# A change to a kernel

A Trainium2 kernel in Tile. Each change is traced through the code before it is run; then its result is given, and at the end why.

## The inputs

From the reference program:

~~~python
D_MODEL = 1024
BATCH = 1
SEQ = 512
DEPTH = 2
GRID_W = 64
CTX_LEN = 256
ATTN_HEADS = 4
ATTN_HEAD_DIM = 64
ATTN_V_DIM = 2 * ATTN_HEAD_DIM
ATTN_WIDTH = ATTN_HEADS * ATTN_V_DIM
QK_WIDTH = ATTN_HEADS * 2 * ATTN_HEAD_DIM
POOL_WINDOWS = (2, 4, 8, 16)
POOL_WIDTH = D_MODEL // 4
POOL_GROUP = POOL_WIDTH // len(POOL_WINDOWS)
CONV_WIDTH = D_MODEL // 4
CONV_KERNEL = 31
CONV_PAD = CONV_KERNEL // 2
MIX_WIDTH = ATTN_WIDTH + POOL_WIDTH + CONV_WIDTH
IN_WIDTH = 2 * QK_WIDTH + ATTN_WIDTH + POOL_WIDTH + 2 * CONV_WIDTH
SPLITS = (QK_WIDTH, 2 * QK_WIDTH, 2 * QK_WIDTH + ATTN_WIDTH,
          2 * QK_WIDTH + ATTN_WIDTH + POOL_WIDTH,
          2 * QK_WIDTH + ATTN_WIDTH + POOL_WIDTH + CONV_WIDTH)
FFN_HIDDEN = ((8 * D_MODEL + 3 * 256 - 1) // (3 * 256)) * 256
ROPE_THETA = 10000.0
EPS = 1e-6
BLOCK_Q = 128
DEPTH_2 = 1
V_HEAD_DIM = 128
QK_NOPE_DIM = 128
QK_ROPE_DIM = 64
Q_LORA_RANK = 256
KV_LORA_RANK = 256
MLA_HEADS = D_MODEL // (2 * V_HEAD_DIM)
def setup_inputs(seed=0):
    out = dict(first_inputs(seed))
    for name, value in second_inputs(seed + 1).items():
        if name != "x":
            out[name + "_2"] = value
    return out
def setup_inputs(seed=0):
    import zlib
    import numpy as np
    out = dict(_drawn_inputs(seed))
    spreads = {}
    factors = {'b_mod': 3.061,
     'norm1_g': 8.0,
     'q_norm_g': 8.0,
     'k_norm_g': 8.0,
     'lambda_q1': 6.71,
     'lambda_k1': 8.0,
     'lambda_q2': 27.064,
     'lambda_k2': 2.846,
     'subln_g': 46.277,
     'pool_scale': 8.0,
     'conv_dw_b': 64.0,
     'conv_ln_g': 64.0,
     'conv_ln_b': 64.0,
     'norm2_g': 6.446,
     'ctx_2': 6.376,
     'c_ctx_2': 2.701,
     'b_mod_2': 2.929,
     'g_norm_mix_2': 4.187,
     'g_norm_ffn_2': 16.298,
     'g_q_norm_2': 24.841,
     'w_uq_2': 3.503,
     'g_kv_norm_2': 24.499,
     'lb_fwd_2': 8.0,
     'lb_bwd_2': 8.0,
     'g_hgrn_norm_2': 44.445}
    for name, (base, spread) in spreads.items():
        noise = np.random.default_rng([zlib.crc32(name.encode()), seed]).standard_normal(out[name].shape)
        drawn = base * np.exp(spread * noise) if base else spread * noise
        out[name] = __import__('jax').numpy.asarray(drawn.astype(out[name].dtype))
    for name, factor in factors.items():
        out[name] = (out[name] * factor).astype(out[name].dtype)
    return out
~~~

## The kernel

This version passes the check below. Parts that the changes do not touch are left out, as marked.

~~~python
import math
from contextlib import ExitStack
import numpy as np
import concourse.bass as bass
import concourse.tile as tile
from concourse import mybir
from concourse._compat import with_exitstack
F32 = mybir.dt.float32
F32R = mybir.dt.float32r
I32 = mybir.dt.int32
AF = mybir.ActivationFunctionType
ALU = mybir.AluOpType
# ... lines 13 to 15 left out
NX = 512
NCX = 256
NT = NX + NCX
KD = D // 128
FF = 2816
NJ = FF // 128
# ... lines 22 to 57 left out
def _shape_constants():
# ... lines 59 to 70 left out
    same = (pp[:, None] // 64) == (pp[None, :] // 64)
# ... lines 72 to 76 left out
    L = 256
# ... lines 78 to 92 left out
def layout(inp):
# ... lines 94 to 160 left out
    for l in range(3):
        o[f"w_out{l}"] = np.stack([_ktile(wo[l][:, s * 256:(s + 1) * 256]) for s in range(4)])
        g, u = up[l]
        o[f"w_up{l}"] = np.stack([
            _ktile(np.concatenate([g[:, j * 128:j * 128 + 128], u[:, j * 128:j * 128 + 128]], 1)) for j in range(NJ)])
        parts = []
        for j0, jn, cn in DOWN[l]:
            for s in range(D // cn):
                parts.append(_ktile(dn[l][j0 * 128:(j0 + jn) * 128, s * cn:(s + 1) * cn]))
# ... lines 170 to 176 left out
class Weights:
# ... lines 178 to 180 left out
    def _load(self, spec):
# ... lines 182 to 185 left out
        if kind == "mod":
            raws = []
            for s in halves:
                raw = k.p_raw.tile([128, hn], F32, tag="raw", name="raw")
                nc.sync.dma_start(out=raw, in_=ap[:, s])
                raws.append(raw)
# ... lines 192 to 195 left out
        for s in halves:
            raw = k.p_raw.tile([128, hn], F32, tag="raw", name="raw")
            nc.sync.dma_start(out=raw, in_=ap[:, s])
            for q in (slice(0, hn // 2), slice(hn // 2, hn)):
                h = hi[:, s][:, q]
                nc.scalar.copy(out=h, in_=raw[:, q])
                nc.gpsimd.tensor_tensor(out=lo[:, s][:, q], in0=raw[:, q], in1=h.bitcast(F32), op=ALU.subtract)
        return hi, lo
    def next(self, key):
        while self.done < min(len(self.specs), self.used + 1 + self.ahead):
            self.q.append(self._load(self.specs[self.done][1:]))
            self.done += 1
        assert self.specs[self.used][0] == key, (self.specs[self.used][0], key)
        self.used += 1
        return self.q.pop(0)
class K:
# ... lines 212 to 220 stand in the diff
        mm(ps, lhsT=lh, rhs=rl, start=False, stop=False)
        return mm(ps, lhsT=ll, rhs=rh, start=False, stop=stop)
    def order(self, ins, after):
        self.tc.add_manual_dep(
            ins.ins, after.ins.name,
            mybir.DependencyInfo(mybir.DependencyClass.NoSync, mybir.DependencyReason.DATA), reason="bank")
    def pv(self, name, i=None, n=1):
        o, w = PV_OFF[name]
        if i is None:
            return self.PV[:, o:o + w]
        return self.PV[:, o + i:o + i + n]
    def ps(self, shape, tag="pj"):
        return self.p_ps.tile(shape, F32, tag=tag, name=tag, bufs=2)
    def any_ps(self, shape, tags=("pj", "ap")):
        self.bank = (getattr(self, "bank", 0) + 1) % len(tags)
        return self.ps(shape, tags[self.bank])
    def s2(self, shape, name="s2t"):
        return self.p_ps.tile(shape, F32, tag="s2", name=name, bufs=2)
    def tmp(self, tag, shape):
        return self.p_tmp.tile(shape, F32, tag=tag, name=tag, bufs={"nm": 2, "sq": 2, "ev": 2}.get(tag, 1))
    def small(self, shape, name="smallt"):
        return self.p_small.tile(shape, F32, tag="small", name=name)
# ... lines 243 to 253 left out
    def colsum(self, ps, chunks):
        nc = self.nc
        last = None
        for t in range(ps.shape[1]):
            for i, c in enumerate(chunks):
                j = nc.tensor.matmul(ps[:, t, :], lhsT=c[:, t * 128:t * 128 + 128], rhs=self.ones, start=i == 0, stop=i == len(chunks) - 1)
                if last is not None and i == 0:
                    self.order(j, last)
                last = j
    def rstd_rows(self, chunks, n, scale, r=None, tag="ap"):
        nt = n // 128
        ps = self.ps([128, nt, 128], tag)
        self.colsum(ps, chunks)
        y = self.rsqrt(ps[:, :, 0], scale, nt)
        if r is None:
            r = self.ps([128, n], tag)
        for t in range(nt):
            self.nc.tensor.transpose(r[:, t * 128:t * 128 + 128], y[:, t:t + 1].to_broadcast([128, 128]), self.ident)
        return r
    def split(self, hi, lo, src, lo_eng=None):
        self.nc.scalar.copy(out=hi, in_=src)
# ... lines 275 to 278 left out
    def mod_slot(self, l, s, tag="pj"):
        nc = self.nc
        if (l, s) == (2, 0):
            self.cond("c_2", "c_ctx_2")
        raw = [r.rearrange("p (k n) -> p k n", k=4) for r in self.WM.next(("mod", l, s))]
        ps = self.ps([128, 256], tag)
        for k in range(KD):
            g = 32 * (k % 4)
            nc.tensor.matmul(ps[g:g + 32], lhsT=self.cond_t[:, k, :], rhs=raw[k // 4][:, k % 4, :],
                             start=k < 4, stop=k >= 4, tile_position=(0, g))
        ev = self.tmp("ev", [128, 256])
        def post():
            nc.scalar.copy(out=ev, in_=ps)
        def post2():
            pt = self.ps([128, 2, 128], tag)
            for i in range(2):
                nc.tensor.transpose(pt[:, i, :], ev[:, i * 128:i * 128 + 128], self.ident)
            m = self.MOD[l][:, 2 * s:2 * s + 2, :]
            nc.vector.tensor_reduce(out=m, in_=pt.rearrange("p c (j r) -> p c r j", j=4)[:, :, 0:2, :], axis=AX.X, op=ALU.add)
            bc = lambda ap: ap.unsqueeze(2).to_broadcast([128, 2, 2])
            nc.vector.tensor_tensor(out=m, in0=m, in1=bc(self.pv(f"b_mod{l}", 2 * s, 2)), op=ALU.add)
            q = s // 4
# ... lines 301 to 307 stand in the diff
        n = NX if seg == "x" else NCX
        p = self.p_hx if seg == "x" else self.p_hc
        return [(p.tile([128, n], F32R, tag="h" + seg + "h", name="hh"), p.tile([128, n], F32R, tag="h" + seg + "l", name="hl"))
                for _ in range(KD)]
    def sumsq(self, chunks, n):
        nc = self.nc
        acc = self.tmp("rt", [128, n])
        for i, x in enumerate(chunks):
            sq = self.tmp("sq", [128, n]) if i else acc
            nc.scalar.activation(out=sq, in_=x, func=AF.Square)
            if i:
                nc.vector.tensor_tensor(out=acc, in0=sq, in1=acc, op=ALU.add)
        return acc
    def row_rms(self, x, last):
        nc = self.nc
        sq = []
        for k in range(KD):
            sq.append(self.p_u.tile([128, 256], F32, tag="s", name="s", bufs=8))
            nc.scalar.activation(out=sq[k], in_=x[:, k, :], func=AF.Square)
            if 0 < k < KD - 2 and not last:
                nc.gpsimd.tensor_tensor(out=sq[0], in0=sq[0], in1=sq[k], op=ALU.add)
        return self.rstd_rows(sq if last else [sq[0]] + sq[KD - 2:], 256, 1.0 / D)
# ... lines 330 to 348 left out
    def first_norm(self, xc, xt):
# ... lines 350 to 353 left out
        for x, _, _, _, rc in segs:
            sq = []
# ... lines 356 to 376 left out
    def proj_tm(self, w, ps, h, tok, co, n, kn=KD):
# ... lines 378 to 385 left out
    def proj_tm_group(self, w, ps, hx, hc, g, co=0, n=256, kn=KD):
        self.proj_tm(w, ps, hc if g == 0 else hx, 0 if g == 0 else (g - 1) * 256, co, n, kn)
    def wv(self, key, kn=KD):
# ... lines 389 to 391 left out
        if self.dbg is not None and name in self.dbg:
# ... lines 393 to 445 left out
    def pool_dst(self, l):
        for u in self.up:
            self.nc.gpsimd.memset(u, 0.0)
        def dst(ct, c, n, p):
            o = c + 8 if (l == 0 and c < NCX) else (c + 24 if l == 0 else c - NCX + 8)
            self.nc.scalar.copy(out=self.up[ct][:, o:o + n], in_=p)
        return dst
    def cc(self, c):
        return c if self.CW == NX + NCX + PAD and c < NCX else (c + PAD if self.CW != NX else c - NCX)
    def pool_mix(self, pa, l, ct):
# ... lines 456 to 458 left out
        for L in ([NCX] if l == 0 else []) + [NX]:
            segs.append((L, self.up[ct][:, o:o + L + 16], self.up[ct][:, o + 8:o + 8 + L]))
            o += L + 16
        def means():
            for L, u, v in segs:
                s = [None] * 4
                prev, ln = u, L + 16
                for i in range(2 if ct == 0 else 4):
# ... lines 467 to 469 left out
                    ln -= st
                    add(t[r, 0:ln], prev[r, 0:ln], prev[r, st:st + ln])
# ... lines 472 to 486 left out
        def weights():
            pw = self.tmp("ev", [128, 128])
            nc.sync.dma_start(out=pw, in_=self.I["poolw"][l][:, 128 * ct:128 * ct + 128])
            for L, _, v in segs:
# ... lines 491 to 497 stand in the diff
        m, u = mix[6 + ct][:, 0:W], self.uc[ct]
        acc = mix[3][:, 0:W]
# ... lines 500 to 513 left out
    def conv_ln(self, pa, l, mix, c, L):
# ... lines 515 to 517 left out
        tmp = [self.uc[ct][:, c0:c0 + L] for ct in range(2)]
        def mean():
# ... lines 520 to 525 left out
        def norm():
            r = self.rstd_rows(tmp, L, 1.0 / 256, tag="pj")
            for ct in range(2):
                s = tmp[ct]
                nc.vector.scalar_tensor_tensor(out=m[ct], in0=m[ct], scalar=self.pv(f"lng{l}", ct), in1=r, op0=ALU.mult, op1=ALU.mult)
# ... lines 531 to 537 stand in the diff
        def post():
            for j in range(2):
                self.nc.scalar.copy(out=vs[j][:, 2 * g:2 * g + 2, :], in_=ps[:, :, j * 128:j * 128 + 128])
        return post
    def qk_item(self, w, g, hx, hc, post):
        ps = self.ps([128, 2, 256])
        self.proj_tm_group(w, ps, hx, hc, g)
        return post(g, ps)
    MODS_MIX = [(0, 8, 10, 2), (4, 8, 10, 4)]
    MODS_FFN = [[1] * 6 + [0] * (NJ - 6), [1] * 12 + [0] * (NJ - 12), [0] * NJ]
    SLOT = {"g": 0, "u": 1, "p": 2, "v0": 3, "q0": 4, "q1": 5, "v1": 6, "q2": 7, "q3": 8}
    def windows(self, l):
        gr = ("0", "1", "2") if l == 0 else ("1", "2")
        fm = lambda n: [(n, ct, g) for ct in "01" for g in gr]
        tm = lambda n: [(n, g) for g in "012"]
        taps = [("t", ct, j) for ct in "01" for j in range(0, TAPS, 4)]
        mod = lambda n: [("m",)] * n
        def merge(*ls):
            out = list(ls[0])
            for extra in ls[1:]:
                n, k, r = len(out), 0, []
                for i, it in enumerate(out):
                    r.append(it)
                    while k < len(extra) * (i + 1) // n:
                        r.append(extra[k])
# ... lines 563 to 566 left out
        nm = self.MODS_MIX[l]
        return [
            [it for n in "gu" for it in fm(n) if it[2] != "2"] + [it for n in "gu" for it in fm(n) if it[2] == "2"] + q0 + v0,
            merge(tm("q1") + fm("p"), taps[:7], mod(nm[0])),
            merge(tm("v1") + tm("q2"), taps[7:], mod(nm[1])),
            merge(tm("q3") + [("pool", 0), ("pool", 1)] + [("ln", g) for g in ((0, 1) if l == 0 else (1,))], mod(nm[2])),
            merge([("sp", int(g), k) for g in gr for k in (0, 1)], mod(nm[3])),
# ... lines 574 to 591 stand in the diff
            for t in range(2):
                nc.gpsimd.tensor_tensor(out=y4[:, t], in0=q4[:, t], in1=g4.unsqueeze(2).to_broadcast([128, 2, 2, 64]), op=ALU.mult)
        else:
            tt = slice(2 * g - 2, 2 * g)
            t2 = self.tmp("sq", [128, 8, 64])
            f = lambda x: x.rearrange("p (a c) d -> p a c d", c=2)
            cgt = cg[:, tt].rearrange("p t a d -> p (t a) d").unsqueeze(2)
            sgt = sg[:, tt].rearrange("p t a d -> p (t a) d").unsqueeze(2)
            nc.gpsimd.tensor_tensor(out=f(y), in0=f(qn), in1=cgt.to_broadcast([128, 4, 2, 64]), op=ALU.mult)
            for e in range(2):
                nc.vector.tensor_tensor(
                    out=f(t2)[:, :, :, e::2], in0=f(qn)[:, :, :, 1 - e::2],
                    in1=sgt[:, :, :, e::2].to_broadcast([128, 4, 2, 32]), op=ALU.mult)
            nc.gpsimd.tensor_tensor(out=y, in0=y, in1=t2, op=ALU.add)
    def qk_turn(self, l, g, y, qk):
        nc = self.nc
        y4 = y.rearrange("p (t a c) d -> p t a c d", t=2, a=2)
        a0 = 1 if (l == 1 and g == 0) else 0
        pt = self.ps([128, 2, 256])
        for a in range(a0, 2):
            for t in range(2):
                nc.tensor.transpose(pt[:, a, t * 128:t * 128 + 128], y4[:, t, a].rearrange("p c d -> p (c d)"), self.ident)
        cs = slice(g * 256, g * 256 + 256)
        self.split(qk[:, a0:2, 0, cs], qk[:, a0:2, 1, cs], pt[:, a0:2])
    def softmax_exp(self, pa, s, nk, ss, tag, scale=1.0):
# ... lines 617 to 621 left out
        e = pa.tile([128, NT], F32, tag=tag, name="e", bufs=2)
        nc.scalar.activation(out=e[:, 0:nk], in_=s[:, 0:nk], func=AF.Exp, bias=nm, scale=scale, accum_out=ss)
        return e
    def pv_product(self, pa, e, nk, v, o, after):
# ... lines 626 to 629 left out
        for j0 in range(0, nj, step):
# ... lines 631 to 633 left out
            at = pa.tile([128, 3, 128], F32, tag="at", name="at", bufs=2)
            nc.scalar.copy(out=at[:, 0:step], in_=pt)
# ... lines 636 to 673 left out
        on = pa.tile([128, 2, 128], F32, tag="on", name="on", bufs=2)
# ... lines 675 to 681 left out
        for hd in range(4):
# ... lines 683 to 709 left out
    def ffn(self, l, pf, hx, hc, xt, xc, then, at=None):
# ... lines 711 to 775 left out
    def pool(self, name, bufs=1, side=None):
        return self.tc.tile_pool(name=name, bufs=bufs, side=side, reuse_waits="tile")
    def layer(self, l):
# ... lines 779 to 782 left out
        with self.pool(f"a{l}") as pa:
            self.uc = [pa.tile([128, self.CW + 2 * PAD], F32, tag="uc", name="uc", bufs=2) for ct in range(2)]
            tables = self.qk_tables(pa, l)
            with self.pool(f"mix{l}") as pmix:
# ... lines 787 to 797 left out
                v, qk, ws = [], [], {}
# ... lines 799 to 812 left out
                def issue(it):
                    name = it[0]
                    if name in self.SLOT and name not in ws:
                        ws[name] = self.wv(("in", l, self.SLOT[name]))
                        if name[0] == "v":
                            v.extend(pa.tile([128, 6, 128], F32, tag="v", name="v", bufs=3) for _ in range(2))
                        if name[0] == "q":
                            qk.append(pa.tile([128, 2, 2, NT], F32R, tag="qk", name="qk", bufs=2))
                    w = ws.get(name)
                    if name in dsts:
                        return self.fm_item(w, int(it[1]), seg[it[2]], dsts[name])
                    if name[0] == "v":
                        return self.v_item(w, int(it[1]), hx, hc, v[-2:])
                    if name[0] == "q":
                        return self.qk_item(w, int(it[1]), hx, hc, lambda g, ps, t=qk[-1]: self.qk_post(pa, l, g, ps, t, tables))
                    if name == "m":
                        return self.mod_slot(*self.mods.pop(0))
                    if name == "t":
                        def taps():
                            with self.tc.high_priority(-1500):
                                self.conv_taps(pa, l, mix, int(it[1]), it[2], min(it[2] + 4, TAPS))
                        return taps
                    if name == "pool":
# ... lines 836 to 845 stand in the diff
                cur, k = -1, 0
                for hd in self.attn(pa, l, qk, v, mix, lambda g: splits(g, (3,))):
                    if hd != cur:
                        run(win[cur + 1][k:] if cur >= 0 else ())
                        self.flush_items((f"q{hd}", f"v{hd // 2}"))
                        if hd == 3:
                            hm, hmc = self.new_h("x"), (self.new_h("c") if full else None)
                        cur, k, t = hd, 0, 0
                    t += 1
# ... lines 855 to 874 stand in the diff
        nc = self.nc
        sh = self.tmp("sq", [128, NX])
# ... lines 877 to 888 left out
    def lower_bounds(self, pb):
        nc = self.nc
        self.LB, self.OML = [], []
        for n in ("lbf", "lbb"):
            t = self.pv(n)
            a, b = t[:, 0:4], t[:, 4:8]
            mx = pb.tile([128, 4], F32, name="lbm" + n)
            e = pb.tile([128, 2, 4], F32, name="lbe" + n)
            lb = pb.tile([128, 4], F32, name="lb" + n)
            om = pb.tile([128, 4], F32, name="om" + n)
            nc.vector.tensor_tensor(out=mx, in0=a, in1=b, op=ALU.max)
            nc.vector.tensor_tensor(out=e[:, 0], in0=a, in1=mx, op=ALU.subtract)
            nc.vector.tensor_tensor(out=e[:, 1], in0=b, in1=mx, op=ALU.subtract)
            nc.scalar.activation(out=e, in_=e, func=AF.Exp)
            nc.vector.tensor_tensor(out=mx, in0=e[:, 0], in1=e[:, 1], op=ALU.add)
            nc.vector.reciprocal(out=mx, in_=mx)
            nc.vector.tensor_tensor(out=lb, in0=e[:, 0], in1=mx, op=ALU.mult)
            nc.vector.tensor_scalar(out=om, in0=lb, scalar1=-0.5, scalar2=0.5, op0=ALU.mult, op1=ALU.add)
            nc.vector.tensor_tensor(out=lb, in0=lb, in1=om, op=ALU.add)
            self.LB.append(lb)
            self.OML.append(om)
    def hgrn_items(self, pool, i, hx, hc, into):
        nc = self.nc
        both = [(CTX, NCX, hc), (LAT, NX, hx)]
        into["sig"], into["hq"] = [[], []], []
        ws = {}
        def weights(n):
# ... lines 916 to 918 left out
        def gate(d, j, k):
            if k == 0:
                into["sig"][d].append(pool.tile([128, NT], F32, tag="sig", name="sig", bufs=4))
            s, (c, n, h) = into["sig"][d][j], both[k]
            ps = self.ps([128, n])
            self.proj_fm(weights(d), j * 128, [(ps, h)])
            return lambda: nc.scalar.activation(out=s[:, c], in_=ps, func=AF.Tanh, scale=0.5)
        def value(g):
# ... lines 927 to 929 left out
            self.proj_tm_group(weights(2), ps, hx, hc, g)
            return lambda: nc.scalar.copy(out=into["v"][:, 2 * g:2 * g + 2, :], in_=ps)
        def query(j):
            q = pool.tile([128, NX], F32, tag="hq", name="hq", bufs=2)
            into["hq"].append(q)
            ps = self.ps([128, NX])
            self.proj_fm(weights(3), j * 128, [(ps, hx)])
# ... lines 937 to 943 stand in the diff
        sig, v, hq = inp["sig"], inp["v"], inp["hq"][j]
        states, qis = [], []
# ... lines 946 to 955 stand in the diff
                nc.vector.tensor_tensor_scan(b[:, ::-1], self.rst[:, NT:0:-1], f[:, ::-1], 0.0, ALU.mult, ALU.add)
# ... lines 957 to 969 stand in the diff
            for t, hs in ((self.KH[d], early), (self.KH[1 - d], late)):
                nc.gpsimd.tensor_tensor(out=c3(t)[:, :, hs], in0=c3(ek)[:, :, hs], in1=c3(kk)[:, 4:12, hs], op=ALU.mult)
            nc.vector.tensor_tensor(out=qe, in0=qe, in1=hq, op=ALU.mult)
            nc.scalar.copy(out=c3(self.QL[d])[:, :, late], in_=c3(qe)[:, :, late])
            qi = pg.tile([128, NX], F32, tag="qi", name="qi", bufs=2)
            nc.scalar.activation(out=qi, in_=b[:, LAT], func=AF.Exp)
            nc.gpsimd.tensor_tensor(out=qi, in0=qi, in1=hq, op=ALU.mult)
            qis.append(qi)
# ... lines 978 to 984 stand in the diff
                    nc.tensor.transpose(pt[:, jj], f[:, (j0 + jj) * 128:(j0 + jj) * 128 + 128], self.ident)
                nc.scalar.copy(out=klt[:, j0:j0 + jn], in_=pt[:, 0:jn])
            pa = self.ps([128, 4, 128], "ap")
            for t in range(4):
                ts = slice(t * 128, t * 128 + 128)
                i0 = nc.tensor.matmul(pa[:, t], lhsT=self.KH[d][:, ts], rhs=qe[:, ts], start=True, stop=False)
                if t:
                    self.order(i0, last)
                last = nc.tensor.matmul(pa[:, t], lhsT=self.KH[1 - d][:, ts], rhs=self.QL[d][:, ts], start=False, stop=True)
            nc.vector.copy_predicated(self.AT[d].rearrange("p (a b) -> p a b", a=4), self.tri[:, d].unsqueeze(1).to_broadcast([128, 4, 128]), pa)
            order = list(range(12)) if d == 0 else [3, 2, 1, 0] + list(range(11, 3, -1))
            st = pg.tile([128, 8, 128], F32, tag="st", name="st", bufs=2)
            cur = None
            for g in range(2):
                pp = self.s2([128, 2, 4, 128])
                chunks = [c for c in order[6 * g:6 * g + 6] if c != order[-1]]
                for i, c in enumerate(chunks):
                    r = slice(64 * (c % 2), 64 * (c % 2) + 64)
                    nc.tensor.matmul(pp[:, c % 2, i // 2], lhsT=klt[r, c // 2], rhs=v[r, c // 2, cs], start=True, stop=True)
                for i, c in enumerate(chunks):
                    n = 6 * g + i + 1
                    p = pp[:, c % 2, i // 2]
                    dst = st[:, order[n] - 4] if n >= 4 else pg.tile([128, 128], F32, tag="stc", name="stc", bufs=2)
                    if cur is None:
                        nc.vector.tensor_copy(out=dst, in_=p)
                    else:
# ... lines 1011 to 1017 stand in the diff
        for t in range(4):
            i0 = nc.tensor.matmul(po[:, t], lhsT=asum[:, t], rhs=v[:, t + 2, cs], start=True, stop=False)
            if last is not None:
                self.order(i0, last)
            for d in range(2):
                for hf in range(2):
# ... lines 1024 to 1030 stand in the diff
        r = self.rsqrt(ss, 1.0 / 128, 4)
        nc.vector.tensor_tensor(out=sq, in0=po, in1=r.unsqueeze(2).to_broadcast([128, 4, 128]), op=ALU.mult)
        pt = self.ps([128, 4, 128], "ap")
        for t in range(4):
            nc.tensor.transpose(pt[:, t], sq[:, t], self.ident)
        nc.vector.scalar_tensor_tensor(out=out, in0=pt.rearrange("p a b -> p (a b)"), scalar=self.GHH, in1=out, op0=ALU.mult, op1=ALU.mult)
    def block2_mix(self, pmix):
# ... lines 1038 to 1040 left out
        nc.gpsimd.tensor_scalar(out=self.GHH, in0=self.pv("ghn"), scalar1=0.5, scalar2=None, op0=ALU.mult)
        oml = [pmix.tile([128, NX], F32, name=f"oml{i}") for i in range(4)]
        ins = [{}, {}]
# ... lines 1044 to 1061 stand in the diff
                for j in range(2):
                    self.push(self.out_gate(w, j, hx, om[2 * i + j]))
                self.flush_items()
# ... lines 1065 to 1071 stand in the diff
            hm = self.new_h("x")
            for hd in range(4):
                self.split(hm[hd][0], hm[hd][1], oml[hd])
# ... lines 1075 to 1081 stand in the diff
        nc = self.nc
        ps = self.ps([128, NX])
        self.proj_fm(w, j * 128, [(ps, hx)])
        def post():
            nc.scalar.activation(out=om, in_=ps, func=AF.Tanh, scale=0.5)
            nc.vector.scalar_tensor_tensor(out=om, in0=om, scalar=1.0, in1=ps, op0=ALU.add, op1=ALU.mult)
        return post
    def mla(self, pm, out, fill):
        nc = self.nc
        hx, hc = self.hx, self.hc
        both = [(CTX, NCX, hc), (LAT, NX, hx)]
        tabs = pm.tile([128, 2, NX], F32, name="rope2")
# ... lines 1094 to 1096 left out
        kvn = [pair(NT, f"kvn{j}") for j in range(2)]
        qnn = [pair(NX, f"qnn{j}") for j in range(2)]
        kr = pair(NT, "kr")
        with self.pool("lat", side="right") as pl:
            ckv = [pl.tile([128, NT], F32, name=f"ckv{j}") for j in range(2)]
            kp = pl.tile([128, NT], F32, name="kp")
            cq = [pl.tile([128, NX], F32, name=f"cq{j}") for j in range(2)]
            def proj(w, co, t, c, n, h):
                ps = self.ps([128, n])
                self.proj_fm(w, co, [(ps, h)])
                self.push(lambda: nc.scalar.copy(out=t[:, c], in_=ps))
# ... lines 1108 to 1115 left out
            for j in range(2):
                proj(w, j * 128, cq[j], slice(0, NX), NX, hx)
            self.flush_items()
            with self.tc.high_priority(300):
                self.lora_norm(ckv, [(c, n) for c, n, _ in both], "gkv", kvn)
                self.lora_norm(cq, [(slice(0, NX), NX)], "gq", qnn)
                self.rope2(kp[:, LAT], kp[:, LAT], tabs)
                self.split(kr[0], kr[1], kp)
        for it in fill[0]:
            self.push(it())
# ... lines 1126 to 1128 left out
        with self.pool("mla2", side="right") as pr:
            vs, kns, qns, qrs, ws = {}, {}, {}, {}, {}
            def item_v(hd, g):
# ... lines 1132 to 1135 left out
                def post():
# ... lines 1137 to 1139 left out
            def item_k(hd, i):
                if i == 0:
                    kns[hd] = pair(NT, f"kn{hd}", "kn")
# ... lines 1143 to 1146 left out
            def item_q(hd):
                qns[hd] = pair(NX, f"qn{hd}", "qn")
                ps = self.ps([128, NX])
                self.proj_fm(ws[hd // 2][1], (hd % 2) * 128, [(ps, qnn)], kn=2)
                return lambda: self.split(qns[hd][0], qns[hd][1], ps)
            def item_r(hd):
                qr = qrs[hd] = pr.tile([128, NX], F32R, tag="qr", name="qr", bufs=2)
                ps = self.ps([128, NX])
                self.proj_fm(ws[hd // 2][1], 256 + (hd % 2) * 128, [(ps, qnn)], kn=2)
                def post():
                    q = self.tmp("nm", [128, NX])
                    nc.scalar.copy(out=q, in_=ps)
                    self.rope2(q, q, tabs)
                    nc.scalar.copy(out=qr, in_=q)
                    nc.vector.tensor_tensor(out=qr[64:128], in0=q[64:128], in1=qr[64:128].bitcast(F32), op=ALU.subtract)
                return post
            def head(hd):
# ... lines 1164 to 1166 left out
                for it in ([lambda g=g: item_v(hd, g) for g in range(3)] if hd % 2 == 0 else []) + [
                        lambda: item_r(hd), lambda: item_q(hd), lambda: item_k(hd, 0), lambda: item_k(hd, 1)]:
                    self.push(it(), f"mla{hd}")
            head(0)
            prev, k, n = None, 0, 0
            for hd in range(4):
                self.flush_items((f"mla{hd}",))
                for g in range(2):
                    for i in range(2):
                        if i == 0:
                            og = {n: self.p_small.tile([128, 2], F32, tag="g" + n, name=n, bufs=3) for n in ("r0", "ss")}
                        with self.tc.high_priority(300):
                            e = self.mla_scores(pm, g, i, kns[hd], qns[hd], qrs[hd], kr, og)
                            if prev is not None:
# ... lines 1181 to 1184 left out
                        k += 1
                        m = min(len(fill), len(fill) * k // 14)
# ... lines 1187 to 1192 stand in the diff
        nc = self.nc
        t = slice((2 * g + i) * 128, (2 * g + i) * 128 + 128)
        s = self.s2([128, 1024])
        for ks in (slice(0, 512), slice(512, NT)):
            self.mm3(s[:, ks], qn[0][:, t], qn[1][:, t], kn[0][:, ks], kn[1][:, ks], True, False)
            nc.tensor.matmul(s[:, ks], lhsT=qr[:, t], rhs=kr[0][:, ks], start=False, stop=False)
            nc.tensor.matmul(s[:, ks], lhsT=qr[:, t], rhs=kr[1][:, ks], start=False, stop=True)
        return self.softmax_exp(pm, s, NT, og["ss"][:, i:i + 1], "e0", 1.0 / math.sqrt(192.0))
    def mla_values(self, pm, hd, g, i, e, v, og, out):
# ... lines 1202 to 1205 left out
        og["last"] = self.pv_product(pm, e, NT, v, o[:, i], og["last"])
# ... lines 1207 to 1209 left out
        on = self.tmp("ev", [128, 2, 128])
        nc.vector.tensor_tensor(out=on, in0=o, in1=r.unsqueeze(2).to_broadcast([128, 2, 128]), op=ALU.mult)
# ... lines 1212 to 1214 left out
        nc.scalar.copy(out=out[hd][:, g * 256:g * 256 + 256], in_=pt)
    def load_x(self, pool, name, src, n, bufs=None):
# ... lines 1217 to 1220 left out
        nc, tc, I = self.nc, self.tc, self.I
        es = self.ctx
        con = es.enter_context(tc.tile_pool(name="con", bufs=1))
        self.p_raw = es.enter_context(tc.tile_pool(name="raw", bufs=4))
        self.p_w = es.enter_context(tc.tile_pool(name="w", bufs=2))
        self.p_tmp = es.enter_context(tc.tile_pool(name="tmp", bufs=2))
        self.p_small = es.enter_context(tc.tile_pool(name="small", bufs=4))
        self.p_hx = es.enter_context(tc.tile_pool(name="hx", bufs=KD))
        self.p_ps = es.enter_context(tc.tile_pool(name="ps", bufs=1, space=PSUM))
# ... lines 1230 to 1243 left out
        self.mods = [(l, s) for l in range(3) for s in (0, 4, 1, 5, 2, 6, 3, 7) + tuple(range(8, 24))]
# ... lines 1245 to 1317 left out
        I = self.I
        specs = []
        def std(key, ap, n=2048):
# ... lines 1321 to 1368 left out
def kernel(**inputs):
# ... lines 1370 to 1373 left out
    ins = {}
    for k in INPUTS:
        a = arrays[f"in_{k}"]
        ins[k] = nc.dram_tensor(f"in_{k}", a.shape, mybir.dt.from_np(a.dtype), kind="ExternalInput").ap()
# ... lines 1378 to 1383 left out
~~~

## The check

Each version is built for the chip and then run in the instruction-level simulator with its race detector on. The run must end, and the outputs must be finite and agree with the reference within bounds. A version can fail by a data race, a semaphore race, a deadlock, NaN or inf, wrong values, a read of memory that it has not written, or a refusal by the build. The simulator fills memory that was never written with NaN and refuses most reads of bytes that still belong to an earlier tile. Tile gives a tile its slot at its first write; tiles of one tag take their slots in the order in which the code first writes them, while other ready work may be reordered; a deadlock over slots is found when the kernel is built. The race detector takes semaphore waits and drains, with what follows from them, as order. Queue order serves between TensorE's matmuls and transposes, except in the row-tile case below; on another engine it does not order a compute instruction's write after an earlier compute instruction's read, whatever the distance. It also counts as data races, when nothing orders them, two engines on one PSUM bank and 32-partition quadrant, reads included; two matmuls from different row tiles of one tiling mode into one bank and quadrant; and two Pool instructions in which different Q7 cores both read or both write the same 16 partitions, the cores being counted from each operand's start partition. A wait on an engine's compute instruction covers its earlier compute instructions. Most reads of SBUF or PSUM bytes last written under another tensor's name are refused, padding included.

## Change 1, to the kernel above

~~~diff
--- before.py
+++ after.py
@@ -212,9 +212,10 @@
     def __init__(self, tc, ins, out, ctx, dbg=None, stop=None):
         self.tc, self.nc, self.I, self.out, self.ctx = tc, tc.nc, ins, out, ctx
         self.dbg, self.stop = dbg, stop
-        self.pending = []
+        self.pending, self.clock = [], 0.0
     def mm3(self, ps, lh, ll, rh, rl, start, stop, after=None):
         mm = self.nc.tensor.matmul
+        self.clock += 3 * max(rh.shape[-1], 256) / 2400
         i = mm(ps, lhsT=lh, rhs=rh, start=start, stop=False)
         if after is not None:
             self.order(i, after)
@@ -301,7 +302,7 @@
             if q in (1, 4):
                 g = bc(self.pv(f"n{1 if q == 1 else 2}g{l}", 2 * (s % 4), 2))
                 nc.vector.scalar_tensor_tensor(out=m, in0=m, scalar=1.0, in1=g, op0=ALU.add, op1=ALU.mult)
-        return post, post2
+        return [(0, post), (1, post2)]
     def modcol(self, l, q, k, ci):
         return self.MOD[l][:, 8 * q + k, ci:ci + 1]
     def new_h(self, seg):
@@ -491,7 +492,7 @@
                 ps = self.ps([128, L])
                 nc.tensor.matmul(ps, lhsT=pw, rhs=v, start=True, stop=True)
                 nc.scalar.activation(out=v, in_=ps, func=AF.Identity, scale=self.pv(f"pscale{l}", ct))
-        return means, weights
+        return [(0, means), (14, weights)]
     def conv_taps(self, pa, l, mix, ct, j0, j1):
         nc = self.nc
         W = self.CW
@@ -531,7 +532,7 @@
                 nc.scalar.activation(out=s, in_=m[ct], func=AF.Tanh, scale=0.5, bias=self.LNBH[:, ct:ct + 1])
                 nc.vector.tensor_scalar(out=s, in0=s, scalar1=0.5, scalar2=0.5, op0=ALU.mult, op1=ALU.add)
                 nc.vector.scalar_tensor_tensor(out=m[ct], in0=m[ct], scalar=self.pv(f"lnb{l}", ct), in1=s, op0=ALU.add, op1=ALU.mult)
-        return mean, norm
+        return [(0, mean), (5, norm)]
     def v_item(self, w, g, hx, hc, vs):
         ps = self.ps([128, 2, 256])
         self.proj_tm_group(w, ps, hx, hc, g)
@@ -574,18 +575,19 @@
         ]
     def qk_post(self, pa, l, g, ps, qk, tables):
         y = pa.tile([128, 8, 64], F32, tag="y", name="y", bufs=2)
-        return lambda: self.qk_norm(l, g, ps, y, tables), lambda: self.qk_turn(l, g, y, qk)
+        return [(0, lambda: self.qk_norm(l, g, ps, y, tables)), (10, lambda: self.qk_turn(l, g, y, qk))]
     def qk_norm(self, l, g, ps, y, tables):
         nc = self.nc
         g4, cg, sg = tables
         p8 = ps.rearrange("p t (g d) -> p (t g) d", d=64)
         sq = self.tmp("sq", [128, 8, 64])
+        nc.scalar.copy(out=y, in_=p8)
         nc.scalar.activation(out=sq, in_=p8, func=AF.Square)
         ss = self.p_small.tile([128, 8], F32, tag="ss", name="ss", bufs=4)
         nc.vector.tensor_reduce(out=ss, in_=sq, axis=AX.X, op=ALU.add)
         r = self.rsqrt(ss, 1.0 / 64, 8)
         qn = self.tmp("nm", [128, 8, 64])
-        nc.vector.tensor_tensor(out=qn, in0=p8, in1=r.unsqueeze(2).to_broadcast([128, 8, 64]), op=ALU.mult)
+        nc.vector.tensor_tensor(out=qn, in0=y, in1=r.unsqueeze(2).to_broadcast([128, 8, 64]), op=ALU.mult)
         q4 = qn.rearrange("p (t a c) d -> p t a c d", t=2, a=2)
         y4 = y.rearrange("p (t a c) d -> p t a c d", t=2, a=2)
         if g == 0:
@@ -836,10 +838,11 @@
                         return self.pool_mix(pa, l, it[1])
                     if name == "ln":
                         return self.conv_ln(pa, l, mix, (0, NCX)[it[1]], (NCX, NX)[it[1]])
+                    self.flush_items(("pool", "ln"))
                     return lambda: splits(it[1], ((4, 5, 6, 7), (0, 1, 2))[it[2]])
                 def run(items):
                     for it in items:
-                        self.push(issue(it), it[0])
+                        self.push(issue(it), it[0], {"m": 1.0}.get(it[0], 0.0))
                 win = self.windows(l)
                 nt = 6 if full else 4
                 run(win[0])
@@ -855,20 +858,31 @@
                     n = len(win[hd + 1]) * t // nt
                     run(win[hd + 1][k:n])
                     k = n
+                    self.tick(4.0)
                 self.flush_items()
         return hm, hmc
-    def push(self, posts, name=None):
-        for q in self.pending:
-            q[0].pop(0)()
-        self.pending = [q for q in self.pending if q[0]]
-        if posts is not None:
-            self.pending.append(([posts] if callable(posts) else list(posts), name))
+    def push(self, stages, name=None, cost=0.0):
+        if callable(stages):
+            stages = [(0, stages)]
+        self.pending.append([self.clock + cost + stages[0][0], list(stages), name])
+        self.tick(cost)
+    def tick(self, cost=0.0):
+        self.clock += cost
+        while self.pending and min(q[0] for q in self.pending) <= self.clock:
+            self.stage()
+    def stage(self):
+        q = min(self.pending, key=lambda q: q[0])
+        q[1].pop(0)[1]()
+        if q[1]:
+            q[0] = max(self.clock, q[0]) + q[1][0][0]
+        else:
+            self.pending.remove(q)
     def flush_items(self, names=None):
-        while self.pending and (names is None or any(q[1] in names for q in self.pending)):
-            self.push(None)
+        while any(names is None or q[2] in names for q in self.pending):
+            self.stage()
     def mod_fill(self, n, tag="pj", flush=True):
         for _ in range(n):
-            self.push(self.mod_slot(*self.mods.pop(0), tag))
+            self.push(self.mod_slot(*self.mods.pop(0), tag), None, 1.0)
         if flush:
             self.flush_items()
     def rope2(self, y, src, tabs):
@@ -937,7 +951,7 @@
             return lambda: nc.scalar.copy(out=q, in_=ps)
         return [[lambda d=d, j=j, k=k: gate(d, j, k) for j in range(2) for k in range(2)] for d in range(2)] + [
             [lambda g=g: value(g) for g in range(3)], [lambda j=j: query(j) for j in range(2)]]
-    def hgrn_head(self, pg, hd, inp, out):
+    def hgrn_head(self, ph, pg, hd, inp, out):
         nc = self.nc
         j = hd % 2
         cs = slice(j * 128, j * 128 + 128)
@@ -946,10 +960,10 @@
         for d in range(2):
             f = sig[d][j]
             nc.vector.tensor_scalar(out=f, in0=f, scalar1=self.OML[d][:, hd:hd + 1], scalar2=self.LB[d][:, hd:hd + 1], op0=ALU.mult, op1=ALU.add)
-            kk = pg.tile([128, NT], F32, tag="g3", name="kk", bufs=3)
+            kk = ph.tile([128, NT], F32, tag="g3", name="kk", bufs=3)
             nc.vector.tensor_scalar(out=kk, in0=f, scalar1=-1.0, scalar2=1.0, op0=ALU.mult, op1=ALU.add)
             nc.scalar.activation(out=f, in_=f, func=AF.Ln)
-            b = pg.tile([128, NT], F32, tag="g3", name="b", bufs=3)
+            b = ph.tile([128, NT], F32, tag="g3", name="b", bufs=3)
             if d == 0:
                 nc.vector.tensor_tensor_scan(b, self.rst[:, 0:NT], f, 0.0, ALU.mult, ALU.add)
             else:
@@ -957,13 +971,13 @@
             b3 = b.rearrange("p (c t) -> p c t", t=64)
             ref = (31, 32)[d]
             end = (63, 0)[d]
-            dec = pg.tile([128, 12, 1], F32, tag="dec", name="dec", bufs=2)
+            dec = ph.tile([128, 12, 1], F32, tag="dec", name="dec", bufs=2)
             nc.scalar.activation(out=dec, in_=b3[:, :, end:end + 1], func=AF.Exp)
             x3 = b3[:, 4:12]
             early, late = (slice(0, 32), slice(32, 64))[::1 if d == 0 else -1]
             c3 = lambda t: t.rearrange("p (c t) -> p c t", t=64)
-            qe = pg.tile([128, NX], F32, tag="g2", name="qe", bufs=2)
-            ek = pg.tile([128, NX], F32, tag="g2", name="ek", bufs=2)
+            qe = ph.tile([128, NX], F32, tag="g2", name="qe", bufs=2)
+            ek = ph.tile([128, NX], F32, tag="g2", name="ek", bufs=2)
             nc.vector.tensor_tensor(out=c3(qe), in0=x3, in1=x3[:, :, ref:ref + 1].to_broadcast([128, 8, 64]), op=ALU.subtract)
             nc.scalar.activation(out=ek, in_=qe, func=AF.Exp, scale=-1.0)
             nc.scalar.activation(out=qe, in_=qe, func=AF.Exp)
@@ -978,7 +992,7 @@
             nc.vector.tensor_tensor(out=f.rearrange("p (c t) -> p c t", t=64), in0=b3[:, :, end:end + 1].to_broadcast([128, 12, 64]), in1=b3, op=ALU.subtract)
             nc.scalar.activation(out=f, in_=f, func=AF.Exp)
             nc.vector.tensor_tensor(out=f, in0=f, in1=kk, op=ALU.mult)
-            klt = pg.tile([128, 6, 128], F32, tag="g3", name="klt", bufs=3)
+            klt = ph.tile([128, 6, 128], F32, tag="g3", name="klt", bufs=3)
             for j0, jn in ((0, 4), (4, 2)):
                 pt = self.ps([128, 4, 128], "ap")
                 for jj in range(jn):
@@ -1011,7 +1025,7 @@
                         nc.vector.scalar_tensor_tensor(out=dst, in0=cur, scalar=dec[:, c], in1=p, op0=ALU.mult, op1=ALU.add)
                     cur = dst
             states.append(st)
-        asum = pg.tile([128, 4, 128], F32, tag="g2", name="asum", bufs=2)
+        asum = ph.tile([128, 4, 128], F32, tag="g2", name="asum", bufs=2)
         nc.vector.tensor_tensor(out=asum.rearrange("p a b -> p (a b)"), in0=self.AT[0], in1=self.AT[1], op=ALU.add)
         po = self.ps([128, 4, 128], "ap")
         last = None
@@ -1024,7 +1038,7 @@
                     c = 2 * t + hf
                     last = nc.tensor.matmul(po[64 * hf:64 * hf + 64, t], lhsT=qis[d][:, c * 64:c * 64 + 64], rhs=states[d][:, c],
                                             start=False, stop=d == 1, tile_position=(0, 64 * hf))
-        sq = pg.tile([128, 4, 128], F32, tag="g2", name="hsq", bufs=2)
+        sq = ph.tile([128, 4, 128], F32, tag="g2", name="hsq", bufs=2)
         nc.scalar.activation(out=sq, in_=po, func=AF.Square)
         ss = self.p_small.tile([128, 4], F32, tag="ss", name="ss", bufs=4)
         nc.vector.tensor_reduce(out=ss, in_=sq, axis=AX.X, op=ALU.add)
@@ -1044,18 +1058,18 @@
         items = self.hgrn_items(pmix, 0, hx, hc, ins[0])
         with self.pool("mla") as pm:
             self.mla(pm, oml, items)
-        with self.pool("hgrn") as pg:
+        with self.pool("hgrn1") as ph, self.pool("hgrn") as pg:
+            self.rst = ph.tile([128, NT + 1], F32, name="rst")
+            nc.gpsimd.memset(self.rst, 1.0)
+            nc.gpsimd.memset(self.rst[:, 0:NT + 1:64], 0.0)
+            self.lower_bounds(ph)
+            self.KH = [ph.tile([128, NX], F32, name=f"kh{d}") for d in range(2)]
+            self.QL = [ph.tile([128, NX], F32, name=f"ql{d}") for d in range(2)]
             self.tri = pg.tile([128, 2, 128], I32, name="tri")
             nc.sync.dma_start(out=self.tri.rearrange("p a b -> p (a b)"), in_=self.I["k_tri"])
-            self.rst = pg.tile([128, NT + 1], F32, name="rst")
-            nc.gpsimd.memset(self.rst, 1.0)
-            nc.gpsimd.memset(self.rst[:, 0:NT + 1:64], 0.0)
             self.AT = [pg.tile([128, 512], F32, name=f"at{d}") for d in range(2)]
-            self.KH = [pg.tile([128, NX], F32, name=f"kh{d}") for d in range(2)]
-            self.QL = [pg.tile([128, NX], F32, name=f"ql{d}") for d in range(2)]
-            for t in self.AT + self.KH + self.QL:
+            for t in self.KH + self.QL + self.AT:
                 nc.gpsimd.memset(t, 0.0)
-            self.lower_bounds(pg)
             om = [pg.tile([128, NX], F32, name=f"om{i}") for i in range(4)]
             def gates(i):
                 w = self.wv(("in2", 10 + i))
@@ -1065,7 +1079,7 @@
             gates(0)
             with self.tc.high_priority(300):
                 for hd in range(2):
-                    self.hgrn_head(pg, hd, ins[0], om[hd])
+                    self.hgrn_head(ph, pg, hd, ins[0], om[hd])
             for it in sum(self.hgrn_items(pmix, 1, hx, hc, ins[1]), []):
                 self.push(it())
             gates(1)
@@ -1075,7 +1089,7 @@
             for hd in range(2):
                 self.split(hm[4 + hd][0], hm[4 + hd][1], om[hd])
             for hd in range(2, 4):
-                self.hgrn_head(pg, hd, ins[1], om[hd])
+                self.hgrn_head(ph, pg, hd, ins[1], om[hd])
                 self.split(hm[4 + hd][0], hm[4 + hd][1], om[hd])
         return hm
     def out_gate(self, w, j, hx, om):
@@ -1187,6 +1201,7 @@
                         for it in fill[n:m]:
                             self.push(it())
                         n = m
+                        self.tick(3.5)
             self.mla_values(*prev)
             self.flush_items()
     def mla_scores(self, pm, g, i, kn, qn, qr, kr, og):
~~~

### Trace

1. Hunks in order.
 - `__init__`/`mm3`: adds a Python float `clock`; each `mm3` adds 3·max(N,256)/2400. No buffer.
 - `mod_slot`, `pool_mix`, `conv_ln`, `qk_post`: return lists of (delay, function).
 - `qk_norm`: adds an ACT copy of `p8` (PSUM tag "pj") into `y` (SBUF tag "y", bufs=2); the multiply reads `y`.
 - `issue`: flushes "pool" and "ln" before a split item; `run` gives "m" a cost of 1.0.
 - `push`/`tick`/`stage`/`flush_items`: the earliest due item goes first. `tick(4.0)` in attention, cost 1.0 in `mod_fill`.
 - `hgrn_head`: tags g3, g2, dec move to pool `ph`; qi, st, stc stay in `pg`.
 - `block2_mix`: opens `hgrn1` outside `hgrn`; rst, lower bounds, KH, QL go to `ph`; memsets reordered.
 - `mla`: `tick(3.5)` per tile.

2. What happens to a plain callable post? `push` appends [clock+0+0, [(0,f)], name], then `tick(0)` loops while min due <= clock. The item is due, so f is emitted inside the push. Copies that used to be emitted after the next item's matmuls now precede them. Each PSUM tile is read nearer to its write, which only eases the two "pj" slots.

3. Does `stage` terminate and keep an item's stages in order? It pops index 0. If stages remain, due becomes max(clock, old)+delay; otherwise the item is removed. For "m" at clock T: due T+1, clock becomes T+1, `post` runs, then `post2` is due at T+2. A flush calls `stage` until no named item remains, and each call removes one stage, so it ends.

4. Can three "y" tiles be live with two slots? `y` is now first written in `qk_norm`, and its last reader is `qk_turn`, delayed by 10. A [128,2,256] projection over KD=8 and two token tiles is 16 `mm3` of N=256, 0.32 each, giving 5.12 (the body of `proj_tm` is left out; this rests on it calling `mm3`).
 - Item 0: clock 5.12, norm emitted, turn due 15.12.
 - Item 1: clock 10.24, norm, turn due 20.24.
 - Item 2: clock 15.36, appended with due 15.36. The minimum is 15.12, so turn 0 is emitted first, then norm 2.
 The third `y` write follows the first tile's last read in code. Interleaved "p" and "m" items only increase the clock, and taps leave it unchanged. Across heads, `self.flush_items((f"q{hd}", ...))` empties the turns. The margin is 0.24 and nothing subtracts from the clock.

5. Is there a slot cycle through "pj"? First-write order around item 2 is: ps0, ps1, ps2, then pt of turn 0, each of the earlier two already read. ps0 and ps1 are released after the ACT copy and the Square, which need `y` slots 0 and 1, both free. ps2 then takes a free slot and pt takes the other; pt needs only y0, which norm 0 finished. Once turn 0's transposes end, y2 gets its slot and ps2 is released. No cycle is found.

6. Are the new copy and read legal? `y` is [128,8,64] F32 and `p8` is the rearranged [128,2,256] PSUM tile, the same 512 columns. ACT may read PSUM by the Trainium skill's PSUM page. The multiply now reads `y` and `r`, and writes `qn`, all from partition 0. Then Pool overwrites `y` (`y4[:, t]` or `f(y)`) after DVE has read it: a write after a read on another engine, tracked by tile access and given a semaphore. The Pool result is computed from `qn`, so the values are as before. Both PSUM readers are ACT now, so that bank has no DVE reader beside them.

7. "ev" has two slots. `ev` is written in `post` and read in `post2`. A second "m" pushed at clock T+1 is due T+2, a tie with the first's `post2` (T+2); `min` returns the earlier list entry, so `post2` goes first. Pool `weights` takes one "ev" and its matmul reads it within the same stage. The peak is two. In `layer`, `tick(4.0)` ends each tile's body, so no `post2` crosses into attention emission.

8. Do the delayed pool and conv stages reach their consumers in time? `weights` (14) rewrites `v` inside `up`; `norm` (5) rewrites `m`. Their consumers are the "sp" splits. Each "sp" issue flushes ("pool","ln") before returning its lambda, so all such stages are emitted before the read. Taps are emitted at push: in window 0 each segment's "g" items precede its "u" items and their posts are immediate, so `uc` is complete by window 1. "ln" is in window 3, after taps[7:] of window 2. With l=0, mean of the second segment may now precede norm of the first; the slices `self.uc[ct][:, c0:c0+L]` concern different segments. The printed `norm` reads only `tmp`, `m` and tables; lines 520 to 525 are left out.

9. Attention consumers: `qk` is written by `qk_turn`, and the flush of `q{hd}` comes when the head begins, as in the earlier structure. The "v" copies are immediate. `mix[3]` as tap accumulator is finished in window 2, before head 3. `new_h` tiles get their first write at "sp" or in attention's splits, after all q3 projections were emitted in window 3.

10. Which functions still return tuples? The four visible multi-stage returns were converted. `v_item`, `gate`, `value`, `query`, `out_gate`, `item_q`, `item_r` return callables. `fm_item`, `item_k` and `item_v` have ends left out; the visible `def post():` suggests callables, though the returns are not printed.

11. MLA: posts are immediate, and `flush_items((f"mla{hd}",))` finds nothing left or clears it. `tick(3.5)` only emits due stages. Fill posts write `sig`, `hq` and `v` earlier, harmless to readers in `block2_mix`.

12. HGRN pools: every `g3` tile (kk, b, klt), every `g2` tile (qe, ek, asum, hsq) and `dec` comes from `ph`, so no tag is split. Counts are unchanged, so the two stacked pools take the same bytes as the one. `pg` closes before `ph`. `qi`, `st`, `stc`, `tri`, `AT`, `om` stay in `pg`, as passed.

13. Reads before writes there: `rst` is memset to 1.0, then its stride-64 columns to 0.0, before either scan. `lower_bounds(ph)` reads `self.pv(n)` and tiles it writes itself. KH, QL and AT are all in the memset loop before `hgrn_head`, whose products fill only parts of KH and QL, so the zeros are present. All Pool operands there start at partition 0, so each Q7 core touches its own partitions.

14. Weighing. No certain fault was found. The riskiest new access is the ACT write of `y` while an older `y` awaits its turn; the delay of 10 against 10.24 for two projections, with `min(..., key=lambda q: q[0])`, puts the old turn first. Residual risk lies in the left-out bodies (`proj_tm`, `conv_ln` mean, `fm_item`). The forecast is that the version passes.

Verdict before the run: it passes the check (chance of passing: 82 in 100).

### Result

The version passed the check.

## Why change 1 passed

A near version deadlocked:

~~~text
DeadlockException: Deadlock detected!
Tile ev_3989 (needed by I-3990, InstDMACopy from kernel.py::490) is waiting for a slot of tag 'ev' (without tag= or offset=, a tile's tag is its name) of pool 'tmp' (bufs=2); all of that tag's slots are held by ev_3972, ev_3987.
Tile raw_4225 (needed by I-4226, InstDMACopy from kernel.py::190) is waiting for a slot of tag 'raw' (without tag= or offset=, a tile's tag is its name) of pool 'raw' (bufs=4); all of that tag's slots are held by raw_3974, raw_3976, raw_4133, raw_4135.
If the tiles on a line above must be live at the same time, raise bufs= for their tag or give some of them another tag.
[cut]
~~~

From that version to this one (the hunks that bear on the fault; 9 others are left out):

~~~diff
--- before.py
+++ after.py
@@ -303,5 +303,5 @@
                 g = bc(self.pv(f"n{1 if q == 1 else 2}g{l}", 2 * (s % 4), 2))
                 nc.vector.scalar_tensor_tensor(out=m, in0=m, scalar=1.0, in1=g, op0=ALU.add, op1=ALU.mult)
-        return [(0, post), (2, post2)]
+        return [(0, post), (1, post2)]
     def modcol(self, l, q, k, ci):
         return self.MOD[l][:, 8 * q + k, ci:ci + 1]
@@ -545,6 +545,6 @@
         self.proj_tm_group(w, ps, hx, hc, g)
         return post(g, ps)
-    MODS_MIX = [(0, 6, 10, 8), (2, 6, 8, 8)]
-    MODS_FFN = [[0] * NJ, [1] * 16 + [0] * 6, [0] * NJ]
+    MODS_MIX = [(0, 8, 10, 2), (4, 8, 10, 4)]
+    MODS_FFN = [[1] * 6 + [0] * (NJ - 6), [1] * 12 + [0] * (NJ - 12), [0] * NJ]
     SLOT = {"g": 0, "u": 1, "p": 2, "v0": 3, "q0": 4, "q1": 5, "v1": 6, "q2": 7, "q3": 8}
     def windows(self, l):
~~~

The easiest place to break was tag "ev" of pool `tmp`, with two slots: `post` writes an `ev` that `post2` reads, and the pool item's `weights` takes another for `pw`. The line that keeps it right is `return [(0, post), (1, post2)]`. A mod item pushed at clock T runs `post` at T+1 and sets `post2` due at T+2. The next mod item is due no earlier than T+2, and on a tie `min` returns the older entry, so the old `post2` comes first. At most one mod `ev` is open when `weights` (delay 14) comes due, and `pw` makes two.

The near version had `(2, post2)`. The first `post2` is due at T+3 while the second `post` runs at T+2, so two are open. A `weights` stage due before T+3 then asks for a third slot. The message says so: `ev_3989`, needed by an `InstDMACopy`, waits while `ev_3972` and `ev_3987` hold both. That copy is likely the one from `self.I["poolw"]`. The releasing `post2` needs "pj" tiles first written after the `ps` of `weights`, which waits for `pw`, so the cycle likely closes there. The waiting `raw_4225` is likely downstream. `MODS_MIX` and `MODS_FFN` also differed and move where mod items fall; neither edit was run alone. The deciding rule, first writes of one tag in code order, is Tile's, and the deadlock is found when the kernel is built.

On a chip. No chip run of this version is shown, and a pass in the simulator leaves that open.

The trace in hindsight. Step 7 decided it: it ran the mod item's clock, found the T+2 tie, and counted two "ev" tiles with `weights`; recounted, one open mod tile plus `pw` is two. Step 14 ranked `y` as riskiest (15.12 against 15.36, a margin of 0.24, is right), while the near version broke on "ev", so the ranking missed the tightest tag though step 7 had closed it. Steps 4, 8 and 10 rested on left-out bodies: `proj_tm`, the `conv_ln` mean, the ends of `fm_item`, `item_k` and `item_v`. The pass settles those doubts for the checker, including the slot order of "pj" in step 5 and the pool space in step 12.

To carry over. When a change replaces step-by-step emission with delayed stages, count for each tag the tiles open between a stage that writes and the later stage that reads, with every other user of that tag coming due in between. Compare the delay with the spacing of the items that open such tiles.
